# A change to a kernel

A Trainium2 kernel in raw Bass. Each change is traced through the code before it is run; then its result is given, and at the end why.

## The inputs

From the reference program:

~~~python
D_MODEL = 1024
BATCH = 1
SEQ = 512
DEPTH = 1
GRID_W = 64
CTX_LEN = 256
D_MIX = D_MODEL
D_FOURIER = D_MIX // 2
FOURIER_GROUPS = 4
FOURIER_GD = D_FOURIER // FOURIER_GROUPS
D_RG = D_MIX - D_FOURIER
RG_HEADS = 8
RG_HD = D_RG // RG_HEADS
D_IN = D_FOURIER + 2 * D_RG
CONV_W = 4
CONV_PAD_LO = 2
CONV_PAD_HI = CONV_W - 1 - CONV_PAD_LO
RG_C = 8.0
N_EXPERTS = 32
TOP_K = 4
D_FF = D_MODEL
SWIGLU_LIMIT = 7.0
SWIGLU_ALPHA = 1.702
MOE_BLOCK = 256
N_MOD = 6
EPS = 1e-6
kernel_name = 'hybrid_fourier_rglru_moe_dit'
_drawn_inputs = setup_inputs
def setup_inputs(seed: int = 0) -> dict:
    key = jax.random.key(seed)
    ks = jax.random.split(key, 32)
    def nrm(k, shape, scale):
        return jax.random.normal(k, shape, jnp.float32) * scale
    u = jax.random.uniform(ks[14], (DEPTH, 2, D_RG), jnp.float32, 0.9, 0.999)
    a0 = u ** (1.0 / RG_C)
    rg_lam = jnp.log(a0) - jnp.log1p(-a0)
    return {
        'x': nrm(ks[0], (BATCH, SEQ, D_MODEL), 1.0),
        'c': nrm(ks[1], (BATCH, D_MODEL), 1.0),
        'ctx': nrm(ks[2], (BATCH, CTX_LEN, D_MODEL), 1.0),
        'c_ctx': nrm(ks[3], (D_MODEL,), 1.0),
        'w_mod': nrm(ks[4], (DEPTH, D_MODEL, N_MOD * D_MODEL), 0.5 * D_MODEL ** -0.5),
        'b_mod': nrm(ks[5], (DEPTH, N_MOD * D_MODEL), 0.02),
        'g_norm_mix': 1.0 + nrm(ks[6], (DEPTH, D_MODEL), 0.02),
        'g_norm_ffn': 1.0 + nrm(ks[7], (DEPTH, D_MODEL), 0.02),
        'w_in': nrm(ks[8], (DEPTH, D_MODEL, D_IN), D_MODEL ** -0.5),
        'w_fourier': nrm(ks[9], (DEPTH, FOURIER_GROUPS, FOURIER_GD, FOURIER_GD), FOURIER_GD ** -0.5),
        'conv_w': nrm(ks[10], (DEPTH, CONV_W, D_RG), CONV_W ** -0.5),
        'conv_b': nrm(ks[11], (DEPTH, D_RG), 0.02),
        'rg_w_a': nrm(ks[12], (DEPTH, 2, RG_HEADS, RG_HD, RG_HD), RG_HD ** -0.5),
        'rg_b_a': nrm(ks[13], (DEPTH, 2, D_RG), 0.02),
        'rg_w_x': nrm(ks[15], (DEPTH, 2, RG_HEADS, RG_HD, RG_HD), RG_HD ** -0.5),
        'rg_b_x': nrm(ks[16], (DEPTH, 2, D_RG), 0.02),
        'rg_lam': rg_lam,
        'g_out_fourier': 1.0 + nrm(ks[17], (DEPTH, D_FOURIER), 0.02),
        'g_out_rg': 1.0 + nrm(ks[18], (DEPTH, D_RG), 0.02),
        'w_out': nrm(ks[19], (DEPTH, D_MIX, D_MODEL), D_MIX ** -0.5),
        'w_router': nrm(ks[20], (DEPTH, D_MODEL, N_EXPERTS), D_MODEL ** -0.5),
        'b_router': nrm(ks[21], (DEPTH, N_EXPERTS), 0.01),
        'w_gate_up': nrm(ks[22], (DEPTH, N_EXPERTS, D_MODEL, 2 * D_FF), D_MODEL ** -0.5),
        'b_gate_up': nrm(ks[23], (DEPTH, N_EXPERTS, 2 * D_FF), 0.01),
        'w_down': nrm(ks[24], (DEPTH, N_EXPERTS, D_FF, D_MODEL), D_FF ** -0.5),
        'b_down': nrm(ks[25], (DEPTH, N_EXPERTS, D_MODEL), 0.01),
        'g_final': 1.0 + nrm(ks[26], (D_MODEL,), 0.02),
    }
def setup_inputs(seed=0):
    import zlib
    import numpy as np
    out = dict(_drawn_inputs(seed))
    spreads = {}
    factors = {'g_norm_mix': 5.076,
     'g_norm_ffn': 3.339,
     'rg_b_a': 8.0,
     'rg_b_x': 8.0,
     'g_out_fourier': 6.766,
     'g_out_rg': 7.54,
     'b_router': 21.202,
     'b_gate_up': 22.649,
     'b_down': 64.0,
     'g_final': 7.827}
    for name, (base, spread) in spreads.items():
        noise = np.random.default_rng([zlib.crc32(name.encode()), seed]).standard_normal(out[name].shape)
        drawn = base * np.exp(spread * noise) if base else spread * noise
        out[name] = jnp.asarray(drawn.astype(out[name].dtype))
    for name, factor in factors.items():
        out[name] = (out[name] * factor).astype(out[name].dtype)
    return out
~~~

## The kernel

This version passes the check below. Parts that the changes do not touch are left out, as marked.

~~~python
import numpy as np
import concourse.bass as bass
from concourse import mybir
from contextlib import ExitStack
F32 = mybir.dt.float32
F32R = mybir.dt.float32r
BF16 = mybir.dt.bfloat16
I32 = mybir.dt.int32
U32 = mybir.dt.uint32
ALU = mybir.AluOpType
ACT = mybir.ActivationFunctionType
AX = mybir.AxisListType
P = 128
D = 1024
KD = D // P
NL, NC = 512, 256
TL, TC = NL // P, NC // P
DF = 512
DR = 512
GT = DF // P
RT = DR // P
GRID_W = 64
TAPS, PAD_LO = 4, 2
NE, TOPK = 32, 4
FF = 1024
CH = 512
EPS = 1e-6
LIMIT, ALPHA = 7.0, 1.702
RG_C = 8.0
CG = 2
M = P // CG
HF = FF // 2
GW = HF // CG
YW = D // CG
NS = (NL * TOPK - 1) // M
NI = NE + NS
CK = 2
NCH = 12
NGU = 8
NW = 4
NR = 16
OUT_OF_RANGE = 4096
KB = 1024
COLS = {}
_at = 0
for _name, _n in (("c", KD), ("c_ctx", KD), ("g_mix", KD), ("b_shift", KD), ("b_scale", KD),
                  ("conv_w", TAPS * RT), ("conv_b", RT), ("b_a", 2 * RT), ("b_x", 2 * RT),
                  ("lam", 2 * RT), ("g_f", GT), ("g_r", RT)):
    COLS[_name] = (_at, _at + _n)
    _at += _n
NCOL = _at
CST = {}
# ... lines 53 to 57 left out
NCST = _at
def serpentine_order():
    t = np.arange(NL).reshape(NL // GRID_W, GRID_W)
    t[1::2] = t[1::2, ::-1]
    return t.reshape(-1)
def constants():
    p = np.arange(P)
    c = np.zeros((P, NCST), np.float32)
    def put(name, a):
        c[:, CST[name][0]:CST[name][1]] = a
    put("ident", np.eye(P))
    ang = 2 * np.pi * ((p[:, None] * p[None]) % P) / P
    put("cd", np.cos(ang) / np.sqrt(P))
    put("neg_sd", -np.sin(ang) / np.sqrt(P))
    put("ones", 1.0)
    put("slot", p[None] % M)
    put("before", (p[:, None] < p[None]).astype(np.float32))
    put("expert", np.arange(NE)[None])
    put("expert_of_row", np.where((p // NE % CG)[:, None] == np.arange(CG), (p % NE)[:, None], -1))
    put("part", (p // M)[:, None])
    put("index", p[:, None])
    put("eps", EPS)
    put("single", np.arange(NE)[None] + 0.513)
    put("edge", np.array([-1, *range(M, NL, M)])[None])
    put("token", np.stack([np.tile(p[:, None], (1, TL)), np.tile(P * np.arange(TL) - OUT_OF_RANGE, (P, 1))], 2).reshape(P, 2 * TL))
    n = serpentine_order()
    half = n[0:NL // 2]
    ang = 2 * np.pi * ((half[:, None] * n[None]) % NL) / NL
    dft = np.stack([np.cos(ang), np.sin(ang)])
    dft[1, 0] = 1 - 2 * (n % 2)
    return c, (dft / np.sqrt(NL)).astype(np.float32)
def build(nc, x, ctx, w_mod, b_mod, w_in, w_fourier, rg_w_a, rg_w_x, w_out, w_router, b_router,
          wgu, bias_rows, wd, g_norm_ffn, g_final, cols, cst, dft, out):
    h_dram = nc.dram_tensor("h_rows", (NL, D), F32, kind="Internal").ap()
    y_dram = nc.dram_tensor("out_parts", (NL * CG, YW), F32, kind="Internal").ap()
    with ExitStack() as stack:
        base = 16512
        RING = base
        SLOT = [RING + 16 * KB * i for i in range(6)]
        ZA = RING + 96 * KB
        ZB = ZA + 24 * KB
        ZD = ZB + 22 * KB
        ZX = ZD + 32 * KB
        SM = ZX + 16 * KB
        SBUF_END = 229344
        def at(name, shape, off, dt=F32):
            return nc.alloc_sbuf_tensor_at(name, shape, dt, offset=off)
        small_at = [SM]
        def small(name, shape, dt=F32):
            n = int(np.prod(shape[1:])) * mybir.dt.size(dt)
            t = at(name, shape, small_at[0], dt)
            small_at[0] += -(-n // 32) * 32
            assert small_at[0] <= SBUF_END, name
            return t
        ps = stack.enter_context(nc.psum_tensor("ps", [P, 8, 512], F32))
        def sem(name):
            return stack.enter_context(nc.semaphore(name))
        wm_first = [at("wm_0", [P, 2, 2 * D], ZD), at("wm_1", [P, 2, 2 * D], ZD + 16 * KB),
                    at("wm_2", [P, 2, 2 * D], SLOT[3]), at("wm_3", [P, 2, 2 * D], SLOT[4])]
        wm_rest = [at("wm_a", [P, KD, CH], ZD), at("wm_b", [P, KD, CH], ZD + 16 * KB)]
        x_in = at("x_in", [P, TL, D], ZX)
        c_in = at("c_in", [P, TC, D], ZB)
        xs_c = at("xs_c", [P, TC, D], ZB + 8 * KB)
        junk = at("junk", [P, D], ZB + 16 * KB)
        wf = at("wf", [P, GT, P], ZB + 20 * KB)
        xs_l = at("xs_l", [P, TL, D], SLOT[5])
        win = [at(f"win_{i}", [P, KD, CH], SLOT[(4, 1, 2)[i]]) for i in range(3)]
        hT_l = at("hT_l", [P, KD, NL], ZA)
        hT_c = at("hT_c", [P, KD, NC], ZA + 16 * KB)
        hT_l_hi = at("hT_l_hi", [P, KD, NL], SLOT[0], F32R)
        hT_l_lo = at("hT_l_lo", [P, KD, NL], ZA, F32R)
        hT_c_hi = at("hT_c_hi", [P, KD, NC], SLOT[5], F32R)
        hT_c_lo = at("hT_c_lo", [P, KD, NC], ZA + 16 * KB, F32R)
        win_hi = [at(f"win_hi_{i}", [P, KD, P], SLOT[3] + 4 * KB * i, F32R) for i in range(4)]
        win_lo = [at(f"win_lo_{i}", [P, KD, CH], SLOT[(4, 1, 2)[i]], F32R) for i in range(3)]
        gnf = at("gnf", [P, D], SLOT[5] + 12 * KB)
        bc = at("bc", [P, 4, D], ZX)
        mod_rows = at("mod_rows", [2, 2 * D], ZB)
        fold = [at("f_even", [P, GT, NL // 2], SLOT[5]), at("f_odd", [P, GT, NL // 2], SLOT[5] + 4 * KB)]
        upper = at("f_upper", [P, GT, NL // 2], SLOT[5] + 8 * KB)
        dft_sb = at("dft_sb", [P, 2, TL // 2, NL], SLOT[4])
        Y = at("Y", [P, 2, TL // 2, DF], ZA)
        catF = at("catF", [P, GT, NL], SLOT[5])
        NX = PAD_LO + NC + 1 + PAD_LO + NL + 1
        LAT0 = NC + 3
        xp = [at(f"xp_{i}", [P, NX], ZB + 3200 * i) for i in range(2)]
        cv = at("cv", [P, NX - 3], ZB + 6400)
        NB = NC + NL
        xc = at("xc", [P, RT, NB], ZB + 9600)
        gelu = at("gelu", [P, RT, NL], ZA + 16 * KB)
        Am = at("Am", [P, 2, RT, NB], SLOT[0])
        Um = at("Um", [P, 2, RT, NB], SLOT[1] + 8 * KB)
        Rm = at("Rm", [P, RT, NB], SLOT[3])
        Qm = [at(f"Qm_{i}", [P, NB], ZB + 3200 * i) for i in range(2)]
        sqF = at("sqF", [P, GT, NL], ZB + 9600)
        wo = [at("wo_f", [P, GT, D], ZD), at("wo_r", [P, RT, D], ZD + 16 * KB)]
        wo_r_hi = at("wo_r_hi", [P, 2, RT, CH], SLOT[0], F32R)
        wo_r_lo = at("wo_r_lo", [P, RT, D], ZD + 16 * KB, F32R)
        catR = [at("catR_hi", [P, RT, NL], ZA + 16 * KB, F32R), at("catR_lo", [P, 2, RT, NB], SLOT[1] + 8 * KB, F32R)]
        xl = at("xl", [P, TL, D], ZA)
        Fb = at("Fb", [P, TL, D], SLOT[4])
        h_sb = at("h_sb", [P, TL, D], SLOT[4])
        hT2 = [at(f"hT2_{i}", [P, KD, P], SLOT[5] + 4 * KB * i) for i in range(2)]
        junk2 = at("junk2", [P, D], SLOT[5] + 8 * KB)
        RA = ZX
        lg = at("lg", [P, TL, NE], RA)
        ex = at("ex", [P, TL, NE], RA + 512)
        msk = at("msk", [P, TL, NE], RA + 1536)
        gts = at("gts", [P, TL, NE], RA + 2048)
        gtr = at("gtr", [P, TL, NE], RA + 2560)
        mskb = at("mskb", [P, TL, NE], RA + 3072, BF16)
        gtb = at("gtb", [P, TL, NE], RA + 3328, BF16)
        m8 = at("m8", [P, TL, 8], RA + 3584)
        i8 = at("i8", [P, TL, 8], RA + 3712, U32)
        if8 = at("if8", [P, TL, 8], RA + 3840)
        rs8 = at("rs8", [P, 8], RA + 4480)
        chosen = at("chosen", [P, TL, NE, TOPK], RA + 9 * KB)
        lgT = at("lgT", [NE, NL], RA + 5 * KB)
        tokb = at("tokb", [P, 2 * TL], RA + 4 * KB, BF16)
        blocks = at("blocks", [NE, 1], RA + 4640)
        ends = at("ends", [NE, 1], RA + 4672)
        many, n_many, n_single, at_many, at_single, own = [at(n, [NE, NE], RA + 10 * KB + 128 * i)
            for i, n in enumerate(("many", "n_many", "n_single", "at_many", "at_single", "own"))]
        edges = at("edges", [NE, NL // M], RA + 11 * KB)
        keys = at("keys", [NE, NE], RA + 4704)
        later = at("later", [NE, NE], RA + 4832)
        place = at("place", [NE, 4], RA + 4960)
        active = at("active", [NE, NI], RA + 7 * KB)
        table = at("table", [NE, 3 * NI + 2 * NE + 1], RA + 8 * KB)
        ring = at("ring", [P, NR, CK, 2, HF], SLOT[0])
        window = [at(f"window_{i}", [P, CK, 2, HF], w) for i, w in enumerate((ZD, ZD + 8 * KB, ZD + 16 * KB, ZD + 24 * KB))]
        xg = at("xg", [P, D], ZB + 16 * KB)
        bias_raw = at("bias_raw", [P, 3 * CH], ZB + 14 * KB)
        bias_w = at("bias_w", [P, 3 * CH], ZB + 8 * KB, F32R)
        gfin = at("gfin", [P, D], ZX + 8 * KB)
        osb = at("osb", [P, YW], ZB + 20 * KB)
        gb = at("gb", [P, GW], ZX)
        ub = at("ub", [P, GW], ZX + 1 * KB)
        sg = at("sg", [P, GW], ZX + 2 * KB)
        ab = at("ab", [P, GW], ZX + 3 * KB)
        aT = at("aT", [P, 2, GW // P, P], ZX + 4 * KB)
        xT = at("xT", [P, KD, M], ZB + 14 * KB)
        y_sb = at("y_sb", [P, TL, D], SLOT[0])
        o_sb = at("o_sb", [P, TL, D], SLOT[2])
        junk3 = at("junk3", [P, D], SLOT[3])
        wbd_at = small_at[0]
        wbd = small("wbd", [P, 2, 2 * RT, P])
        csb = small("csb", [P, NCST])
        pc = small("pc", [P, NCOL])
        MM = at("MM", [P, GT, 2, P], SLOT[5] + 12 * KB)
        csil = small("csil", [P, KD, 2])
        sh = small("sh", [P, KD, 2])
        sc = small("sc", [P, KD, 2])
        ss = small("ss", [P, 6])
        nsp = small("nsp", [P, 3, 2 * RT])
        sp_t = small("sp_t", [P, 6, 2 * RT])
        rsf = small("rsf", [P, 4, TL])
        wr = small("wr", [P, KD, NE])
        br = small("br", [P, NE])
        beforeb = small("beforeb", [P, P], BF16)
        onesb = small("onesb", [P, P], BF16)
        small_at[0], keep = wbd_at, small_at[0]
        posm = small("posm", [P, TL, NE])
        meta = small("meta", [P, TL, NE, 5], BF16)
        item_e = small("item_e", [P, NI + 2])
        item_o = small("item_o", [P, NI + 2])
        item_i = small("item_i", [P, NI + 2], I32)
        item_p = small("item_p", [P, NI + 1], I32)
        order_i = small("order_i", [P, NE], I32)
        before_i = small("before_i", [P, NE], I32)
        n_items = small("n_items", [P, 1], I32)
        sel = small("sel", [P, TL, P], BF16)
        metab = small("metab", [P, TL, 5], BF16)
        pick = small("pick", [P, P], F32R)
        msb = small("msb", [P, 5])
        idx_n = small("idx_n", [P, 1], I32)
        idx_h = small("idx_h", [P, 1], I32)
        idx_c = small("idx_c", [P, 1], I32)
        table_kept = small("table_kept", [P, 1])
        gate_n = small("gate_n", [P, 1])
        gate_h = small("gate_h", [P, 1])
        assert small_at[0] <= wbd_at + 8 * KB
        small_at[0] = keep
        def col(name):
            a, b = COLS[name]
            return pc[:, a:b]
        def const(name):
            a, b = CST[name]
            return csb[:, a:b]
# ... lines 247 to 254 left out
        names = """ld_cols ld_cst ld_wf ld_ctx ld_x ld_wm0 ld_wm1 ld_wm2 ld_wm3 ld_win0 ld_win1 ld_win2 ld_wbd
            ld_zm0 ld_zm1 ld_bc ld_gnf ld_wo0 ld_wo1 ld_wr ld_bias dve_step act_step
            bias_hi csil_ready mod_done mod_copied mod_turned zeroed t_done t_by_act t_by_dve
            root_in film_ready bf_ready ssq_in xs_ready hl_by_act hl_by_dve
            hc_hi hc_t hc_lo hl_t win_hi_ready win_lo_ready mm_done mm_copied xr_done xr_copied conv_done
            gr_done gelu_done f_done f_upper f_copied gate_mm sig_done z_ready z_done bc_ready y_done y_copied
            dft_done sqF_ready cf_copied ssf_done sp_ready ix_ready a_ready th_ready q_ready w_ready root_ready
            rg_ready sqr_ready ssr_done root_heads rsf_ready catR_hi_ready catR_lo_ready
            wo_hi_ready wo_lo_ready pf_done pf_copied pr_done pr_read x2_ready ssq_ffn rt_ffn lg_copied
            h_ready h_stored blocks_ready begin_done ended_ready items_done ht_done ht_copied lg_done
            tok_picked tok_done m8_ready ex_ready mask_ready pos_done table_ready xg_zero bias_ready
            gate_free lg_turned dve_u slot_used moved_a moved_b meta_done at_done xt_done
            bias_used held g_ready act_ready sel_ready idx_ready cur_ready pick_ready s_sig aT_ready
            xT_ready o_copied gathered scattered ssq_out
            rt_out out_ready stored"""
        S = {n: sem(n) for n in names.split()}
        w_ld = [sem(f"w_loaded_{c}") for c in range(NCH)]
        def load_chunk(sp, c, e, p):
            s = bass.ds((p * NCH + c) & (NR - 1), 1)
            src = wgu[e, c, :, :] if c < NGU else wd[e, c - NGU, :, :]
            sp.dma_start(ring[:, s, :, :, :].rearrange("p s k g n -> p (s k g n)"), src).then_inc(w_ld[c], 16)
        def ring_chunk(c, p):
            return ring[:, bass.ds((p * NCH + c) & (NR - 1), 1), :, :, :].rearrange("p s k g n -> p (s k) g n")
        WBD_ZERO, BC_ZERO, EDGES_ZERO = 1, 2, 3
        ROW_SUMS = (0, 1, 4, 5, 6, 7)
        CHUNKS_A, CHUNKS_B = (0, 1, 2, 3, 4, 5, 8, 9), (6, 7, 10, 11)
        def wait_moved(eng, c, item):
            if c in CHUNKS_A:
                eng.wait_ge(S["moved_a"], len(CHUNKS_A) * item + CHUNKS_A.index(c) + 1)
            else:
                eng.wait_ge(S["moved_b"], len(CHUNKS_B) * item + CHUNKS_B.index(c) + 1)
        def pair(i):
            return ps[:, 2 * i:2 * i + 2, :].rearrange("p b n -> p (b n)")
        TC_U, TU = KD // 2, KD // 2 + KD
        def T_unit(u):
            if u < TC_U:
                return hT_c[:, 2 * u:2 * u + 2, :].rearrange("p k n -> p (k n)")
            return hT_l[:, u - TC_U, :]
        def lg_bank(t):
            return 2 if t == TL - 1 else 0
        def fourier_pair(t):
            return pair((2, 3, 1, 2)[t])
        def win_tile(j):
            i = (1, 2, 0)[j // 4]
            cols_j = slice((j % 4) * P, (j % 4 + 1) * P)
            return win[i][:, :, cols_j], win_hi[j % 4], win_lo[i][:, :, cols_j]
        block = stack.enter_context(nc.Block())
        @block.sync
        def _(sp):
            def load(dst, src, name, n=16):
                sp.dma_start(dst, src).then_inc(S[name], 16)
            load(pc[:, :], cols, "ld_cols")
            load(csb[:, :], cst, "ld_cst")
            load(c_in[:, :, :], rows(ctx), "ld_ctx")
            load(x_in[:, :, :], rows(x), "ld_x")
            for i in range(4):
                load(wm_first[i][:, :, :], wm_v[:, 2 * i:2 * i + 2, 0:2 * D], f"ld_wm{i}")
            load(win[1][:, :, :], win_v[:, :, CH:2 * CH], "ld_win1")
            load(wf[:, :, :], w_fourier.rearrange("g i j -> i g j"), "ld_wf")
            sp.wait_ge(S["zeroed"], BC_ZERO)
            load(bc[0:1, :, :].rearrange("p a d -> p (a d)"), b_mod[2 * D:6 * D].partition_broadcast(1), "ld_bc")
            for i in range(8):
                if i < 2:
                    sp.wait_ge(S["mod_done"], i + 1)
                else:
                    sp.wait_ge(S["z_ready"], i - 1)
                load(wm_rest[i % 2][:, :, :], wm_v[:, :, (4 + i) * CH:(5 + i) * CH], f"ld_zm{i % 2}")
                if i == 1:
                    load(win[2][:, :, :], win_v[:, :, 2 * CH:3 * CH], "ld_win2")
                    sp.wait_ge(S["zeroed"], WBD_ZERO)
                    for a, w in enumerate((rg_w_a, rg_w_x)):
                        v = w.rearrange("d (t s) i j -> s i (d t) j", s=2)
                        for h in range(2):
                            load(wbd[64 * h:64 * h + 64, a, :, 64 * h:64 * h + 64], v[h], "ld_wbd")
                if i == 2:
                    sp.wait_ge(S["mod_done"], 4)
                    load(win[0][:, :, :], win_v[:, :, 0:CH], "ld_win0")
                    load(wr[:, :, :], w_router.rearrange("(k p) e -> p k e", p=P), "ld_wr")
                    load(br[0:NE, 0:1], b_router.rearrange("(e o) -> e o", o=1), "ld_wr")
            sp.wait_ge(S["z_ready"], 7)
            load(wo[0][:, :, :], wo_v[:, 0:4, :], "ld_wo0")
            sp.wait_ge(S["f_done"], GT)
            load(dft_sb[:, 0, :, :], dft[0].rearrange("(m p) n -> p m n", p=P), "ld_wf")
            load(dft_sb[:, 1, :, :], dft[1].rearrange("(m p) n -> p m n", p=P), "ld_wf")
            sp.wait_ge(S["y_done"], 4)
            load(gnf[:, :], g_norm_ffn.partition_broadcast(P), "ld_gnf")
            sp.wait_ge(S["z_ready"], 8)
            load(wo[1][:, :, :], wo_v[:, 4:8, :], "ld_wo1")
            sp.wait_ge(S["dft_done"], GT)
            load(xl[:, :, :], rows(x), "ld_x")
            sp.wait_ge(S["ssf_done"], 1)
            load(bias_raw[:, :], bias_rows, "ld_bias")
            def store_h(t):
                sp.wait_ge(S["h_ready"], t + 1)
                sp.dma_start(h_dram[t * P:(t + 1) * P, :], h_sb[:, t, :]).then_inc(S["h_stored"], 16)
            sp.wait_ge(S["pf_done"], TL)
            load_chunk(sp, 6, 0, 0)
            load_chunk(sp, 7, 0, 0)
            store_h(0)
            store_h(1)
            sp.wait_ge(S["pr_done"], TL)
            for c in range(4):
                load_chunk(sp, c, 0, 0)
            store_h(2)
            store_h(3)
            load_chunk(sp, 4, 0, 0)
            load_chunk(sp, 5, 0, 0)
            sp.wait_ge(S["lg_done"], TL)
            load_chunk(sp, 10, 0, 0)
            load_chunk(sp, 11, 0, 0)
            sp.wait_ge(S["h_stored"], 16 * TL)
            sp.wait_ge(S["gathered"], 16)
            load_chunk(sp, 8, 0, 0)
            load_chunk(sp, 9, 0, 0)
            sp.wait_ge(S["table_ready"], 1)
            n = sp.value_load(n_items[0:1, 0:1], min_val=NE, max_val=NI)
            def last_item_ahead_of(i):
                return sp.value_load(before_i[0:1, bass.ds(i, 1)], min_val=0, max_val=NI)
            def load_expert(i, ahead, ahead_of_last):
                e = sp.value_load(order_i[0:1, bass.ds(i, 1)], min_val=0, max_val=NE - 1)
                for c in range(NCH):
                    if c >= NR - NCH:
                        wait_moved(sp, c - (NR - NCH), ahead)
                    elif ahead_of_last is not None:
                        wait_moved(sp, c + 2 * NCH - NR, ahead_of_last)
                    sp.nop(nofuse=True)
                    sp.wait_ge(w_ld[c], 16 * i)
                    sp.nop(nofuse=True)
                    load_chunk(sp, c, e, i)
            sp.wait_ge(S["scattered"], 16)
            load_expert(1, last_item_ahead_of(1), None)
            with sp.Fori(2, NE) as i:
                last = last_item_ahead_of(i - 1)
                load_expert(i, last_item_ahead_of(i), last)
            load(gfin[:, :], g_final.partition_broadcast(P), "ld_gnf")
            sp.wait_ge(S["gathered"], 16 * (n + 1))
            sp.wait_ge(S["scattered"], 16 * (n + 2))
            for t in range(TL):
                sp.dma_start(y_sb[:, t, :], y_dram.rearrange("(n j) d -> n (j d)", j=CG)[t * P:(t + 1) * P, :]).then_inc(S[f"ld_wm{t}"], 16)
            for t in range(TL):
                sp.wait_ge(S["out_ready"], t + 1)
                sp.dma_start(out[t * P:(t + 1) * P, :], o_sb[:, t, :]).then_inc(S["stored"], 16)
            sp.wait_ge(S["stored"], 16 * TL)
        @block.gpsimd
        def _(pool):
            nc.gpsimd.memset(wbd[:, :, :, :], 0.0).then_inc(S["zeroed"], 1)
            pool.wait_ge(S["ld_cst"], 16)
            nc.gpsimd.tensor_copy(beforeb[:, :], const("before"))
            nc.gpsimd.tensor_copy(onesb[:, :], ones).then_inc(S["bf_ready"], 1)
            pool.wait_ge(S["xs_ready"], TC + TL)
            nc.gpsimd.memset(bc[:, :, :], 0.0).then_inc(S["zeroed"], 1)
            def win_part(j):
                pool.wait_ge(S["win_hi_ready"], j + 1)
                raw, hi, lo = win_tile(j)
                nc.gpsimd.tensor_tensor(lo, raw, hi[:, :, :].bitcast(F32), ALU.subtract).then_inc(S["win_lo_ready"], 1)
            for j in range(4):
                win_part(j)
            pool.wait_ge(S["film_ready"], 1)
            for i in range(2):
                nc.gpsimd.memset(xp[i][:, 0:PAD_LO], 0.0)
                nc.gpsimd.memset(xp[i][:, PAD_LO + NC:PAD_LO + NC + 3], 0.0)
                last = nc.gpsimd.memset(xp[i][:, NX - 1:NX], 0.0)
            last.then_inc(S["zeroed"], 1)
            for k in range(KD):
                pool.wait_ge(S["hc_hi"], k + 1)
                nc.gpsimd.tensor_scalar(hT_c[:, k, :], hT_c[:, k, :], sc[:, k, 1:2], sh[:, k, 1:2], ALU.mult, ALU.add).then_inc(S["hc_t"], 1)
            for k in range(KD):
                pool.wait_ge(S["hc_t"], k + 1)
                last = nc.gpsimd.tensor_tensor(hT_c_lo[:, k, :], hT_c[:, k, :], hT_c_hi[:, k, :].bitcast(F32), ALU.subtract)
            last.then_inc(S["hc_lo"], 1)
            for j in range(4, 12):
                win_part(j)
            for n in range(2 * RT):
                d, t = n // RT, n % RT
                pool.wait_ge(S["a_ready"], n + 1)
                if n == 0:
                    pool.wait_ge(S["conv_done"], RT)
                if n >= 2:
                    pool.wait_ge(S["w_ready"], n - 1)
                nc.gpsimd.tensor_tensor(Qm[n % 2][:, :], Am[:, d, t, :], Am[:, d, t, :], ALU.mult).then_inc(S["q_ready"], 1)
            def wo_part(n):
                pool.wait_ge(S["wo_hi_ready"], n + 1)
                nc.gpsimd.tensor_tensor(wo_r_lo[:, :, n * CH:(n + 1) * CH], wo[1][:, :, n * CH:(n + 1) * CH],
                                        wo_r_hi[:, n, :, :].bitcast(F32), ALU.subtract).then_inc(S["wo_lo_ready"], 1)
# ... lines 439 to 450 left out
            def gather():
                pool.indirect_dma_start(xg[0:M, :], None, h_dram, bass.IndirectOffsetOnAxis(ap=idx_n[0:M, 0:1], axis=0),
                                        bounds_check=last_row, oob_is_err=False).then_inc(S["gathered"], 16)
# ... lines 454 to 473 left out
                        pool.nop(nofuse=True)
                        gather()
                    with pool.If(b == n):
                        scatter(b)
        @block.scalar
        def _(act):
            A = nc.scalar.activation
            def copy_sums(j0, j1):
                for j in range(j0, j1):
                    i = ROW_SUMS[j]
                    act.wait_ge(S["z_done"], j + 1)
                    A(bc[:, i // 2, (i % 2) * CH:(i % 2 + 1) * CH], ps[:, 2 + i % 2, :], ACT.Copy).then_inc(S["bc_ready"], 1)
            def root_heads(i):
                act.wait_ge(S[("ssf_done", "ssr_done")[i]], 1)
                A(rsf[:, 2 + i, :], ps[:, 0, TL * i:TL * (i + 1)], ACT.Sqrt, bias=const("eps"), scale=1.0 / DF).then_inc(S["root_heads"], 1)
            def copy_fourier(t):
                act.wait_ge(S["pf_done"], t + 1)
                A(Fb[:, t, :], fourier_pair(t), ACT.Copy, scale=rsf[:, 0, t:t + 1]).then_inc(S["pf_copied"], 1)
            act.wait_ge(S["ld_cols"], 16)
            a0 = COLS["c"][0]
            A(sp_t[:, 0:2, :].rearrange("p a b -> p (a b)"), pc[:, a0:a0 + 2 * KD], ACT.Sigmoid).then_inc(S["act_step"], 1)
            def norm(t0, t1, src, name):
                act.wait_ge(S[name], 16)
                for t in range(t0, t1):
                    if t:
                        act.wait_ge(S["ssq_in"], t)
                    A(junk[:, :], src[:, t - t0, :], ACT.Square, accum_out=ss[:, t:t + 1]).then_inc(S["ssq_in"], 1)
                act.wait_ge(S["ssq_in"], t1)
                A(ss[:, t0:t1], ss[:, t0:t1], ACT.Sqrt, bias=const("eps"), scale=1.0 / D).then_inc(S["root_in"], 1)
            act.wait_ge(S["ld_cst"], 16)
            norm(0, TC, c_in, "ld_ctx")
            norm(TC, TC + TL, x_in, "ld_x")
            def evac_T(u):
                act.wait_ge(S["t_done"], u + 1)
                A(T_unit(u), ps[:, u % 4, :], ACT.Copy).then_inc(S["t_by_act"], 1)
            for u in range(0, TU, 2):
                evac_T(u)
            def win_part(j):
                if j % 4 == 0:
                    act.wait_ge(S[f"ld_win{(1, 2, 0)[j // 4]}"], 16)
                if j == 0:
                    act.wait_ge(S["mod_done"], 3)
                if j >= 4:
                    act.wait_ge(S[("xr_done", "gr_done")[j // 4 - 1]], j % 4 + 1)
                raw, hi, lo = win_tile(j)
                A(hi[:, :, :], raw, ACT.Copy).then_inc(S["win_hi_ready"], 1)
            for j in range(4):
                win_part(j)
            act.wait_ge(S["film_ready"], 1)
            act.wait_ge(S["t_by_dve"], TU // 2)
            act.wait_ge(S["t_by_act"], TU // 2)
            for k in range(KD):
                A(hT_l_hi[:, k, :], hT_l[:, k, :], ACT.Identity, bias=sh[:, k, 0:1], scale=sc[:, k, 0:1]).then_inc(S["hl_by_act"], 1)
            for k in range(KD):
                A(hT_c_hi[:, k, :], hT_c[:, k, :], ACT.Identity, bias=sh[:, k, 1:2], scale=sc[:, k, 1:2]).then_inc(S["hc_hi"], 1)
            act.wait_ge(S["zeroed"], EDGES_ZERO)
            for t in range(RT):
                act.wait_ge(S["xr_done"], t + 1)
                if t >= 2:
                    act.wait_ge(S["conv_done"], t - 1)
                A(xp[t % 2][:, PAD_LO:PAD_LO + NC], ps[:, t % 2, 0:NC], ACT.Copy)
                A(xp[t % 2][:, NC + 5:NC + 5 + NL], ps[:, 2 + t % 2, :], ACT.Copy).then_inc(S["xr_copied"], 1)
                win_part(4 + t)
            for t in range(RT):
                act.wait_ge(S["gr_done"], t + 1)
                win_part(8 + t)
                A(gelu[:, t, :], ps[:, 4 + t, :], ACT.Gelu_apprx_tanh).then_inc(S["gelu_done"], 1)
            act.wait_ge(S["sp_ready"], 1)
            A(sp_t[:, 2, :], sp_t[:, 1, :], ACT.Exp, scale=-1.0).then_inc(S["sp_ready"], 1)
            for g in range(GT):
                act.wait_ge(S["f_done"], g + 1)
                A(upper[:, g, :], ps[:, 4 + g, NL // 2:], ACT.Copy).then_inc(S["f_upper"], 1)
            for d in range(2):
                for t in range(RT):
                    n = 2 * (RT * d + t)
                    act.wait_ge(S["gate_mm"], n + 1)
                    if d == 1 and t == 0:
                        act.wait_ge(S["root_ready"], RT)
                        act.wait_ge(S["ix_ready"], 2 * RT)
                    A(Rm[:, t, :], pair(n % 2)[:, NC:NC + NB], ACT.Sigmoid,
                      bias=pc[:, COLS["b_a"][0] + RT * d + t:COLS["b_a"][0] + RT * d + t + 1]).then_inc(S["sig_done"], 1)
                    act.wait_ge(S["gate_mm"], n + 2)
                    A(Um[:, d, t, :], pair((n + 1) % 2)[:, NC:NC + NB], ACT.Sigmoid,
                      bias=pc[:, COLS["b_x"][0] + RT * d + t:COLS["b_x"][0] + RT * d + t + 1]).then_inc(S["sig_done"], 1)
                if d == 0:
                    act.wait_ge(S["sp_ready"], 3)
                for t in range(RT):
                    m = RT * d + t
                    act.wait_ge(S["sig_done"], 2 * m + 1)
                    A(Am[:, d, t, :], Rm[:, t, :], ACT.Exp, scale=nsp[:, 0, m:m + 1]).then_inc(S["a_ready"], 1)
                for t in range(RT):
                    m = RT * d + t
                    act.wait_ge(S["a_ready"], m + 1)
                    A(Rm[:, t, :], Rm[:, t, :], ACT.Tanh, scale=nsp[:, 1, m:m + 1]).then_inc(S["th_ready"], 1)
                if d == 1:
                    act.wait_ge(S["ix_ready"], 3 * RT)
                    for g in range(GT):
                        act.wait_ge(S["dft_done"], g + 1)
                        A(sqF[:, g, :], ps[:, 4 + g, :], ACT.Square).then_inc(S["sqF_ready"], 1)
                    for g in range(GT):
                        A(catF[:, g, :], ps[:, 4 + g, :], ACT.Copy, scale=pc[:, COLS["g_f"][0] + g:COLS["g_f"][0] + g + 1]).then_inc(S["cf_copied"], 1)
                    copy_sums(0, 2)
                for t in range(RT):
                    m = RT * d + t
                    act.wait_ge(S["w_ready"], m + 1)
                    A(Rm[:, t, :], Rm[:, t, :], ACT.Sqrt).then_inc(S["root_ready"], 1)
            root_heads(0)
            copy_sums(2, len(ROW_SUMS))
            act.wait_ge(S["rsf_ready"], 1)
            copy_fourier(0)
            copy_fourier(1)
            for t in range(RT):
                act.wait_ge(S["rg_ready"], t + 1)
                A(Um[:, 1, t, NC:], Um[:, 0, t, NC:], ACT.Square).then_inc(S["sqr_ready"], 1)
                A(catR[0][:, t, :], Um[:, 0, t, NC:], ACT.Copy, scale=pc[:, COLS["g_r"][0] + t:COLS["g_r"][0] + t + 1]).then_inc(S["catR_hi_ready"], 1)
            copy_fourier(2)
            copy_fourier(3)
            act.wait_ge(S["ld_bias"], 16)
            A(bias_w[:, :], bias_raw[:, :], ACT.Copy).then_inc(S["bias_hi"], 1)
            root_heads(1)
            act.wait_ge(S["rsf_ready"], 2)
            def square_x2(t):
                act.wait_ge(S["x2_ready"], t + 1)
                if t:
                    act.wait_ge(S["ssq_ffn"], t)
                A(junk2[:, :], xl[:, t, :], ACT.Square, accum_out=ss[:, t:t + 1]).then_inc(S["ssq_ffn"], 1)
            def root_x2(t):
                act.wait_ge(S["ssq_ffn"], t + 1)
                A(rsf[:, 3, t:t + 1], ss[:, t:t + 1], ACT.Sqrt, bias=const("eps"), scale=1.0 / D).then_inc(S["rt_ffn"], 1)
            def copy_hT2(t):
                act.wait_ge(S["ht_done"], 2 * t + 2)
                if t >= 2:
                    act.wait_ge(S["lg_done"], t - 1)
                A(hT2[t % 2][:, :, :].rearrange("p k n -> p (k n)"), pair(2 + t % 2), ACT.Copy).then_inc(S["ht_copied"], 1)
            for t in range(TL - 1):
                square_x2(t)
                root_x2(t)
            copy_hT2(0)
            act.wait_ge(S["ht_done"], 4)
            A(sh[:, :, 0], ps[:, 1, 256:256 + KD], ACT.Copy)
            copy_hT2(1)
            square_x2(3)
            root_x2(3)
            copy_hT2(2)
            copy_hT2(3)
            act.wait_ge(S["m8_ready"], 1)
            for t in range(TL):
                last = A(ex[:, t, :], lg[:, t, :], ACT.Exp, bias=rs8[:, t:t + 1])
            last.then_inc(S["ex_ready"], 1)
            for c in range(NW):
                act.wait_ge(w_ld[c], 16)
                A(window[c][:, :, :, :], ring_chunk(c, 0), ACT.Copy).then_inc(S["moved_a"], 1)
            def copy_aT(h, b):
                act.wait_ge(S["at_done"], 2 * b + 1 + h)
                A(aT[:, h, :, :].rearrange("p i n -> p (i n)"), ps[:, 3, h * GW:(h + 1) * GW], ACT.Copy).then_inc(S["aT_ready"], 1)
            def sigmoid(h, b):
                act.wait_ge(S["g_ready"], 2 * b + 1 + h)
                A(sg[:, :], gb[:, :], ACT.Sigmoid, scale=ALPHA).then_inc(S["s_sig"], 1)
            def move(c, p, b):
                act.wait_ge(w_ld[c], 16 * p + 16)
                act.wait_ge(S["slot_used"], NCH * b + c - NW + 1)
                act.nop(nofuse=True)
                A(window[c % NW][:, :, :, :], ring_chunk(c, p), ACT.Copy).then_inc(S["moved_b"], 1)
            act.wait_ge(S["table_ready"], 1)
            n = act.value_load(n_items[0:1, 0:1], min_val=NE, max_val=NI)
            with act.Fori(0, NI) as b:
                with act.If(b < n):
                    p = act.value_load(item_p[0:1, bass.ds(b, 1)], min_val=0, max_val=NE - 1)
                    A(table_kept[:, :], ones[:, 0:1], ACT.Sigmoid)
                    sigmoid(0, b)
                    move(6, p, b)
                    move(7, p, b)
                    copy_aT(0, b)
                    sigmoid(1, b)
                    move(10, p, b)
                    copy_aT(1, b)
                    move(11, p, b)
            def square_out(t):
                act.wait_ge(S[f"ld_wm{t}"], 32)
                if t:
                    act.wait_ge(S["ssq_out"], t)
                A(junk3[:, :], y_sb[:, t, :], ACT.Square, accum_out=ss[:, t:t + 1]).then_inc(S["ssq_out"], 1)
            def root_out(t):
                act.wait_ge(S["ssq_out"], t + 1)
                A(rsf[:, 1, t:t + 1], ss[:, t:t + 1], ACT.Sqrt, bias=const("eps"), scale=1.0 / D).then_inc(S["rt_out"], 1)
            for t in range(TL):
                square_out(t)
                root_out(t)
        @block.vector
        def _(dve):
            V = nc.vector
            steps = [0]
            def link(ins):
                steps[0] += 1
                ins.then_inc(S["dve_step"], 1)
                dve.wait_ge(S["dve_step"], steps[0])
# ... lines 670 to 676 left out
            def norm(t0, t1, i, src, dst):
                dve.wait_ge(S["root_in"], i + 1)
                link(V.reciprocal(ss[:, t0:t1], ss[:, t0:t1]))
                for t in range(t0, t1):
                    V.tensor_scalar(dst[:, t - t0, :], src[:, t - t0, :], ss[:, t:t + 1], None, ALU.mult).then_inc(S["xs_ready"], 1)
            def evac_T(u):
                dve.wait_ge(S["t_done"], u + 1)
                V.tensor_copy(T_unit(u), ps[:, u % 4, :]).then_inc(S["t_by_dve"], 1)
# ... lines 685 to 707 left out
            for s in range(2):
                last = V.tensor_copy(MM[:, :, s, :], ps[:, 6 + s, :].rearrange("p (g j) -> p g j", g=GT))
            last.then_inc(S["mm_copied"], 1)
            def z_chunk(i):
# ... lines 712 to 714 left out
                W, Z = wm_rest[i % 2], bc[:, i // 2, (i % 2) * CH:(i % 2 + 1) * CH]
# ... lines 716 to 722 left out
            for t in range(RT):
# ... lines 724 to 727 left out
                X = xp[t % 2]
# ... lines 729 to 747 left out
            link(V.scalar_tensor_tensor(q_, q_, 2.0, s_, ALU.mult, ALU.add))
            V.tensor_scalar(nsp[:, 0, :], q_, -RG_C, None, ALU.mult)
            V.tensor_scalar(nsp[:, 1, :], q_, RG_C, None, ALU.mult).then_inc(S["sp_ready"], 1)
            z_chunk(RT + 2)
            def f_fold(g0, g1):
# ... lines 753 to 764 left out
            def y_copy(i):
                dve.wait_ge(S["y_done"], i + 1)
                last = V.tensor_copy(Y[:, i // 2, i % 2, :], ps[:, 4 + i, :])
                if i == 2:
                    link(last)
                    last = V.tensor_copy(Y[0:1, 1, 0, :], ps[0:1, 2, :])
                last.then_inc(S["y_copied"], 1)
            def ix(d):
                for t in range(RT):
                    dve.wait_ge(S["sig_done"], 2 * (RT * d + t) + 2)
                    V.tensor_tensor(Um[:, d, t, :], Um[:, d, t, :], xc[:, t, :], ALU.mult).then_inc(S["ix_ready"], 1)
            def weigh(d):
                for t in range(RT):
                    m = RT * d + t
                    dve.wait_ge(S["q_ready"], m + 1)
                    dve.wait_ge(S["th_ready"], m + 1)
                    V.scalar_tensor_tensor(Rm[:, t, :], Qm[m % 2][:, :], 1.0, Rm[:, t, :], ALU.add, ALU.mult).then_inc(S["w_ready"], 1)
            def drive(d):
                for t in range(RT):
                    m = RT * d + t
                    dve.wait_ge(S["root_ready"], m + 1)
                    V.tensor_tensor(Um[:, d, t, :], Um[:, d, t, :], Rm[:, t, :], ALU.mult).then_inc(S["ix_ready"], 1)
            def scan(d):
                for t in range(RT):
                    a, u = Am[:, d, t, :], Um[:, d, t, :]
                    if t == 0:
                        dve.wait_ge(S["ix_ready"], 2 * RT * (d + 1))
                        if d == 1:
                            dve.wait_ge(S["a_ready"], 2 * RT)
                    if d == 0:
                        link(V.tensor_tensor_scan(u[:, 0:NC], a[:, 0:NC], u[:, 0:NC], 0.0, ALU.mult, ALU.add))
# ... lines 796 to 815 left out
            def rstd_heads(i):
                dve.wait_ge(S["root_heads"], i + 1)
                V.reciprocal(rsf[:, i, :], rsf[:, 2 + i, :]).then_inc(S["rsf_ready"], 1)
# ... lines 819 to 830 left out
            def gated_fourier(t):
                dve.wait_ge(S["pf_copied"], t + 1)
                link(V.tensor_tensor(Fb[:, t, :], Fb[:, t, :], bc[:, 0, :], ALU.mult))
                link(V.tensor_tensor(xl[:, t, :], xl[:, t, :], Fb[:, t, :], ALU.add))
            def residual(t):
                dve.wait_ge(S["pr_done"], t + 1)
                V.scalar_tensor_tensor(Fb[:, t, :], pair(1 + t % 3), rsf[:, 1, t:t + 1], bc[:, 0, :], ALU.mult, ALU.mult).then_inc(S["pr_read"], 1)
                dve.wait_ge(S["pr_read"], t + 1)
                V.tensor_tensor(xl[:, t, :], xl[:, t, :], Fb[:, t, :], ALU.add).then_inc(S["x2_ready"], 1)
            def ffn_norm(t):
                dve.wait_ge(S["rt_ffn"], t + 1)
                link(V.reciprocal(rsf[:, 3, t:t + 1], rsf[:, 3, t:t + 1]))
                V.scalar_tensor_tensor(h_sb[:, t, :], xl[:, t, :], rsf[:, 3, t:t + 1], bc[:, 2, :], ALU.mult, ALU.mult).then_inc(S["h_ready"], 1)
            def move(c, p):
                dve.wait_ge(w_ld[c], 16 * p + 16)
                V.tensor_copy(window[c % NW][:, :, :, :], ring_chunk(c, p)).then_inc(S["moved_a"], 1)
# ... lines 847 to 861 left out
            def pick_slots(b, e):
                return V.scalar_tensor_tensor(sel[:, :, :], const("slot").unsqueeze(1).to_broadcast([P, TL, P]),
                                              item_o[:, bass.ds(b, 1)], posm[:, :, bass.ds(e, 1)].to_broadcast([P, TL, P]),
                                              ALU.add, ALU.is_equal)
            def pick_meta(e):
                return V.tensor_copy(metab[:, :, :], meta[:, :, bass.ds(e, 1), :].rearrange("p t e s -> p t (e s)"))
            def pick_tokens(b, e):
                pick_meta(e)
                pick_slots(b, e).then_inc(S["sel_ready"], 1)
            def pick_expert(b):
                V.tensor_scalar(pick[:, :].rearrange("p (j m) -> p j m", j=CG), const("expert_of_row").unsqueeze(2).to_broadcast([P, CG, M]),
                                item_e[:, bass.ds(b, 1)], None, ALU.is_equal).then_inc(S["pick_ready"], 1)
            def gates_of_rows(v):
                dve.wait_ge(S["meta_done"], v)
                V.tensor_copy(msb[:, :], ps[:, 7, 0:5]).then_inc(S["gate_free"], 1)
                dve.wait_ge(S["gate_free"], v)
                V.tensor_reduce(gate_n[:, :], msb[:, 2:5], AX.X, ALU.add)
            def hold_numbers(v):
                V.scalar_tensor_tensor(idx_h[:, :], idx_n[:, :], float(CG), const("part"), ALU.mult, ALU.add)
                V.tensor_copy(gate_h[:, :], gate_n[:, :]).then_inc(S["held"], 1)
                dve.wait_ge(S["held"], v)
            def numbers(v):
                gates_of_rows(v)
                V.scalar_tensor_tensor(idx_n[:, :], msb[:, 0:1], float(OUT_OF_RANGE), msb[:, 1:2], ALU.add, ALU.add).then_inc(S["idx_ready"], 1)
            def logits(t0, t1):
                V.tensor_scalar(lgT[:, t0 * P:t1 * P], ps[0:NE, lg_bank(t0), t0 * P:t1 * P], br[0:NE, 1:2], None, ALU.add).then_inc(S["lg_copied"], 1)
# ... lines 888 to 915 left out
            def gates():
                dve.wait_ge(S["ex_ready"], 1)
                link(V.tensor_tensor(ex[:, :, :], ex[:, :, :], msk[:, :, :], ALU.mult))
                link(V.tensor_reduce(rs8[:, 4:4 + TL], ex[:, :, :], AX.X, ALU.add))
                link(V.reciprocal(rs8[:, 4:4 + TL], rs8[:, 4:4 + TL]))
                link(V.tensor_tensor(gts[:, :, :], ex[:, :, :], rs8[:, 4:4 + TL].unsqueeze(2).to_broadcast([P, TL, NE]), ALU.mult))
            def split_gates():
                link(V.tensor_copy(meta[:, :, :, 2], gts[:, :, :]))
                link(V.tensor_tensor(gtr[:, :, :], gts[:, :, :], meta[:, :, :, 2], ALU.subtract))
                link(V.tensor_copy(meta[:, :, :, 3], gtr[:, :, :]))
                link(V.tensor_tensor(gts[:, :, :], gtr[:, :, :], meta[:, :, :, 3], ALU.subtract))
                link(V.tensor_copy(meta[:, :, :, 4], gts[:, :, :]))
# ... lines 928 to 986 left out
            def shift_rows(v):
                dve.wait_ge(S["xt_done"], v)
                V.tensor_tensor(xT[:, :, :], ps[:, 4, :].rearrange("p (k m) -> p k m", k=KD), shift_col.to_broadcast([P, KD, M]), ALU.add
                                ).then_inc(S["xT_ready"], 1)
# ... lines 991 to 1011 left out
                    def second(c):
                        dve.wait_ge(S["slot_used"], NCH * b + c - NW + 1)
                        move(c, p)
                    def first_of_next(c):
                        dve.wait_ge(S["slot_used"], NCH * b + NCH + c - NW + 1)
                        move(c, p_next)
# ... lines 1018 to 1040 left out
            def scaled(t):
                dve.wait_ge(S["rt_out"], t + 1)
                link(V.reciprocal(rsf[:, 1, t:t + 1], rsf[:, 1, t:t + 1]))
                V.scalar_tensor_tensor(o_sb[:, t, :], y_sb[:, t, :], rsf[:, 1, t:t + 1], gfin[:, :], ALU.mult, ALU.mult).then_inc(S["out_ready"], 1)
# ... lines 1045 to 1047 left out
        def _(pe):
            MMUL = nc.tensor.matmul
# ... lines 1050 to 1065 left out
            def mod_rows_of(i):
                pe.wait_ge(S[f"ld_wm{i}"], 16)
                for k in (2 * i, 2 * i + 1):
                    for q in range(4):
                        last = MMUL(ps[32 * q:32 * q + 2, 6, :], csil[:, k, :], wm_first[i][:, k % 2, q * CH:(q + 1) * CH],
                                    start=(k == 0), stop=(k == KD - 1))
                last.then_inc(S["mod_done"], 1)
# ... lines 1073 to 1094 left out
            def latents(j, bank, waits=False):
                return project(j, bank, hT_l_hi, hT_l_lo, NL, waits)
            def context(j, bank):
                return project(j, bank, hT_c_hi, hT_c_lo, NC)
# ... lines 1099 to 1107 left out
            for t in range(RT):
                latents(4 + t, 4 + t).then_inc(S["gr_done"], 1)
            for g in range(GT):
                pe.wait_ge(S["gelu_done"], g + 1)
                latents(8 + g, 4 + g).then_inc(S["f_done"], 1)
# ... lines 1113 to 1127 left out
            def z_sum(j, i):
                if j >= 2:
                    pe.wait_ge(S["bc_ready"], j - 1)
                pe.wait_ge(S["z_ready"], i + 1)
                MMUL(ps[:, 2 + i % 2, :], ones, bc[:, i // 2, (i % 2) * CH:(i % 2 + 1) * CH], start=True, stop=True).then_inc(S["z_done"], 1)
# ... lines 1133 to 1135 left out
            for s in range(2):
                for m in range(TL // 2):
                    for g in range(GT):
                        last = MMUL(ps[:, 4 + 2 * s + m, g * P:(g + 1) * P], fold[s][:, g, m * P:(m + 1) * P], MM[:, g, s, :],
                                    start=True, stop=True)
# ... lines 1141 to 1144 left out
            pe.wait_ge(S["ld_wf"], 48)
            for g in range(GT):
                for s in range(2):
                    for m in range(TL // 2):
# ... lines 1149 to 1154 left out
            def sum_rows(j0, j1):
                for j in range(j0, j1):
                    z_sum(j, ROW_SUMS[j])
            sum_rows(0, 2)
            def square_sums(i, sq, name):
                for t in range(TL):
                    for g in range(GT):
                        last = MMUL(ps[:, 0, TL * i + t:TL * i + t + 1], sq(g, t), ones[:, 0:1], start=(g == 0), stop=(g == GT - 1))
                last.then_inc(S[name], 1)
            def project_fourier(t):
                for n in range(2):
                    for k in range(GT):
                        last = MMUL(fourier_pair(t)[:, n * CH:(n + 1) * CH], catF[:, k, t * P:(t + 1) * P], wo[0][:, k, n * CH:(n + 1) * CH],
                                    start=(k == 0), stop=(k == GT - 1))
                last.then_inc(S["pf_done"], 1)
            def project_recurrent(t):
# ... lines 1171 to 1184 left out
                last.then_inc(S["pr_done"], 1)
            pe.wait_ge(S["sqF_ready"], GT)
            square_sums(0, lambda g, t: sqF[:, g, t * P:(t + 1) * P], "ssf_done")
            pe.wait_ge(S["cf_copied"], GT)
            pe.wait_ge(S["ld_wo0"], 16)
            project_fourier(0)
# ... lines 1191 to 1216 left out
            def route(t):
                pe.wait_ge(S["ht_copied"], t + 1)
                for k in range(KD):
                    last = MMUL(ps[0:NE, lg_bank(t), t * P:(t + 1) * P], wr[:, k, :], hT2[t % 2][:, k, :], start=(k == 0), stop=(k == KD - 1))
                last.then_inc(S["lg_done"], 1)
            def shift_columns():
                pe.wait_ge(S["z_ready"], 4)
                for k in range(KD):
                    MMUL(ps[:, 1, 256 + k:257 + k], bc[:, 1, k * P:(k + 1) * P], ones[:, 0:1], start=True, stop=True)
            def route_shift():
                for k in range(KD):
                    MMUL(ps[0:NE, 0, 3 * P:3 * P + 1], wr[:, k, :], shift_col[:, k, :], start=(k == 0), stop=(k == KD - 1))
            def turn_logits(t0, t1):
                pe.wait_ge(S["lg_copied"], 1 + (t0 == TL - 1))
                for t in range(t0, t1):
                    last = nc.tensor.transpose(ps[:, 1, t * NE:(t + 1) * NE], lgT[:, t * P:(t + 1) * P], ident[0:NE, 0:NE])
                last.then_inc(S["lg_turned"], 1)
# ... lines 1234 to 1256 left out
            def slots_meta(v):
                pe.wait_ge(S["sel_ready"], v)
                for t in range(TL):
                    last = MMUL(ps[:, 7, 0:5], sel[:, t, :], metab[:, t, :], start=(t == 0), stop=(t == TL - 1))
                last.then_inc(S["meta_done"], 1)
# ... lines 1262 to 1267 left out
            def rows_to_channels(v):
                pe.wait_ge(S["gathered"], v)
                pe.nop(nofuse=True)
                for k in range(KD):
                    last = nc.tensor.transpose(ps[:, 4, k * M:(k + 1) * M], xg[0:M, k * P:(k + 1) * P], ident[0:M, 0:M])
                last.then_inc(S["xt_done"], 1)
# ... lines 1274 to 1278 left out
            def bias(bank):
                return MMUL(ps[:, bank, :], pick[:, :], bias_w[:, bank * CH:(bank + 1) * CH], start=True, stop=False)
# ... lines 1281 to 1330 left out
_PERM = serpentine_order()
def expert_biases(b_gate_up, b_down):
    gu = np.asarray(b_gate_up)[0].reshape(NE, 2, 2, CG, GW).transpose(3, 0, 2, 1, 4).reshape(CG, NE, 2 * CH)
    dn = np.asarray(b_down)[0].reshape(NE, CG, YW).transpose(1, 0, 2)
    rows = np.concatenate([gu, dn], axis=2).reshape(CG * NE, 3 * CH)
    return np.ascontiguousarray(np.concatenate([rows, rows]))
def gate_up_chunks(w):
    v = np.asarray(w)[0].reshape(NE, NGU // 2, CK, P, 2, 2, HF)
    return np.ascontiguousarray(v.transpose(0, 5, 1, 3, 2, 4, 6)).reshape(NE, NGU, P, CK * 2 * HF)
def down_chunks(w):
    v = np.asarray(w)[0].reshape(NE, NCH - NGU, CK, P, D)
    return np.ascontiguousarray(v.transpose(0, 1, 3, 2, 4)).reshape(NE, NCH - NGU, P, CK * D)
def kernel(x, c, ctx, c_ctx, w_mod, b_mod, g_norm_mix, g_norm_ffn, w_in, w_fourier, conv_w,
# ... lines 1344 to 1363 left out
    args = [nc.dram_tensor(f"in_{k}", v.shape, mybir.dt.from_np(v.dtype), kind="ExternalInput").ap()
            for k, v in arrays.items()]
    out = nc.dram_tensor("out_rows", (NL, D), F32, kind="ExternalOutput").ap()
# ... lines 1367 to 1372 left out
~~~

## The check

Each version is built for the chip and then run in the instruction-level simulator with its race detector on. The run must end, and the outputs must be finite and agree with the reference within bounds. A version can fail by a data race, a semaphore race, a deadlock, NaN or inf, wrong values, a read of memory that it has not written, or a refusal by the build. The simulator fills memory that was never written with NaN and refuses most reads of bytes that still belong to an earlier tile.

## Change 1, to the kernel above

~~~diff
--- before.py
+++ after.py
@@ -149,7 +149,7 @@
         Um = at("Um", [P, 2, RT, NB], SLOT[1] + 8 * KB)
         Rm = at("Rm", [P, RT, NB], SLOT[3])
         Qm = [at(f"Qm_{i}", [P, NB], ZB + 3200 * i) for i in range(2)]
-        sqF = at("sqF", [P, GT, NL], ZB + 9600)
+        sqF = at("sqF", [P, GT, NL], SLOT[4] + 8 * KB)
         wo = [at("wo_f", [P, GT, D], ZD), at("wo_r", [P, RT, D], ZD + 16 * KB)]
         wo_r_hi = at("wo_r_hi", [P, 2, RT, CH], SLOT[0], F32R)
         wo_r_lo = at("wo_r_lo", [P, RT, D], ZD + 16 * KB, F32R)
@@ -561,18 +561,17 @@
                     m = RT * d + t
                     act.wait_ge(S["sig_done"], 2 * m + 1)
                     A(Am[:, d, t, :], Rm[:, t, :], ACT.Exp, scale=nsp[:, 0, m:m + 1]).then_inc(S["a_ready"], 1)
-                for t in range(RT):
-                    m = RT * d + t
-                    act.wait_ge(S["a_ready"], m + 1)
-                    A(Rm[:, t, :], Rm[:, t, :], ACT.Tanh, scale=nsp[:, 1, m:m + 1]).then_inc(S["th_ready"], 1)
                 if d == 1:
-                    act.wait_ge(S["ix_ready"], 3 * RT)
                     for g in range(GT):
                         act.wait_ge(S["dft_done"], g + 1)
                         A(sqF[:, g, :], ps[:, 4 + g, :], ACT.Square).then_inc(S["sqF_ready"], 1)
                     for g in range(GT):
                         A(catF[:, g, :], ps[:, 4 + g, :], ACT.Copy, scale=pc[:, COLS["g_f"][0] + g:COLS["g_f"][0] + g + 1]).then_inc(S["cf_copied"], 1)
                     copy_sums(0, 2)
+                for t in range(RT):
+                    m = RT * d + t
+                    act.wait_ge(S["a_ready"], m + 1)
+                    A(Rm[:, t, :], Rm[:, t, :], ACT.Tanh, scale=nsp[:, 1, m:m + 1]).then_inc(S["th_ready"], 1)
                 for t in range(RT):
                     m = RT * d + t
                     act.wait_ge(S["w_ready"], m + 1)
~~~

### Trace

1. Hunks, in order.
 - `sqF` moves from `ZB + 9600` to `SLOT[4] + 8 * KB`, with shape, dtype and name unchanged.
 - In the activation stream the d=1 Tanh loop moves behind the `sqF`, `catF` and `copy_sums(0, 2)` block.
 - `act.wait_ge(S["ix_ready"], 3 * RT)` disappears. Touched: PSUM banks 2 to 7; `dft_done`, `sqF_ready`, `cf_copied`, `bc_ready`, `th_ready`.

2. New home of `sqF`. It takes 4*512*4 = 8 KiB, at RING+72 KiB to RING+80 KiB. `dft_sb` takes 2*2*512*4 = 8 KiB at SLOT[4], ending at RING+72 KiB, so the two only touch. `Rm` is 4*768*4 = 12 KiB in SLOT[3] and ends before SLOT[4].

3. Earlier owners of those bytes. Can `win[0]` or `win_lo[0]` still be read? The readers of `win_lo[0]` are `latents(8 + g, 4 + g)`, counted by `f_done`; `win[0]` is read before that, by `win_part` on ACT and Pool, and PE waits for `win_lo_ready` before each of those `latents`. The sync queue waits `f_done` 4 before loading `dft_sb`, and PE waits `ld_wf` 48 before the transform. `sqF` is written after `dft_done` g+1, hence after those reads. `wm_3` is older still. This side is ordered.

4. Later owner. `Fb[:, 2, :]` and `Fb[:, 3, :]` lie exactly over `sqF`. PE reads `sqF` in `square_sums(0, ...)`, which raises `ssf_done`. The activation engine waits for that in `root_heads(0)`, before `copy_fourier(2)`. `Fb[:, 0, :]` and `Fb[:, 1, :]` cover only `dft_sb`, dead after `dft_done` 4. No overlap in time.

5. Moved Tanh. For d=1, t=0, m=4, it waits `a_ready` 5 and rewrites `Rm[:, 0, :]`; for t=3, m=7, it waits `a_ready` 8. The Exp reads precede it. `weigh(1)` waits `th_ready` 5 to 8, and Sqrt waits `w_ready` 5 to 8, so values keep their order.

6. Could the move close a cycle? ACT now needs `dft_done` 4 and `z_done` 2 before Tanh. `z_done` 1 and 2 need `z_ready` 1 and 2, which are early. `dft_done` presumably follows `y_copy`; were that behind `weigh(1)` on the vector queue, a hang would result. The vector call order is in left-out lines. The printed lines show no such cycle.

7. PSUM. The d=1 sigmoid reads of banks 0 to 3 precede the moved block on ACT, as before. The Square and Copy reads of banks 4 to 7 keep `dft_done`; `copy_sums` keeps `z_done`. All operands are fp32 on ScalarE from PSUM, which is legal. No new bank access appears.

8. What else leaned on the removed wait? Count 12 of `ix_ready` consists of `ix(0)` 4, `drive(0)` 4 and `ix(1)` 4. It said that `ix(1)` had finished reading `xc`. The old chain was: `ix_ready` 12, then `sqF_ready` 4, then `ssf_done`, then the sync queue's `sp.wait_ge(S["ssf_done"], 1)` and `load(bias_raw[:, :], bias_rows, "ld_bias")`.

9. Bytes of that load. `bias_raw` is 3*512*4 = 6144 B at ZB+14336 to ZB+20480. `xc` spans ZB+9600 to ZB+21888, with 3072 B per t. The load covers the end of t=1 (from ZB+12672), all of t=2 (ZB+15744 to 18816), and the start of t=3. `ix(1)` reads these as `xc[:, t, :]` in `V.tensor_tensor(Um[:, d, t, :], Um[:, d, t, :], xc[:, t, :], ALU.mult)`.

10. Does another chain order them? After the change, `ssf_done` needs the ACT sigmoids, `dft_done` and PE. ACT's remaining `ix_ready` wait is 8, which covers only `ix(0)` and `drive(0)`. `ix(1)` waits for `sig_done`, which ACT raises, but nothing printed flows back from `ix(1)`. Sync also waits `z_ready` 8 and `dft_done` 4. These would cover `ix(1)` only if `z_chunk(7)` or the last `y_copy` stood behind it on the vector queue; that sequence is left out. `scan(0)` is long work on that queue and may delay `ix(1)`.

11. `bias_w` at ZB+8192 to ZB+14336 also crosses `xc`. Its ACT write follows `rg_ready` 4, after the d=1 recurrence has used its inputs. That one closes; the DMA write does not.

12. Weighing. The new `sqF` place is sound. The dropped wait was also the only printed edge keeping the `bias_raw` DMA off `xc`, and the Trainium skill page "Trainium Architecture — The Big Picture" says engines synchronize only through semaphores. The expected first failure is a race between the `bias_raw` load and the vector reads of `xc[:, 1:4, :]`, unless the unseen vector order happens to cover it. A hang through `weigh(1)` ranks lower.

Verdict before the run: it fails with a data race (chance of passing: 36 in 100).

### Result

The version failed with a data race.

~~~text
RaceCondition: Single-core race (core 0)
WRITE(bias_raw_143) without proper synchronization with prior op READ(xc_89) which is DVE instruction #194, but this WRITE is only synchronized with DVE instructions through #192. The current op is SDMA packets on HWDGE queue of SP (qSPDynamicHW) engines 0,1,2,3,4,5,6,7,8,9,10,11,12,13,14,15 (#33 on engine 0).
Prior Instruction I-1720 : DVE TensorTensor wait:S[sig_done]>=12 out=[dt.float32@Um_92_set+3840:[[6144, 128], [1, 768]]] in=[dt.float32@Um_92_set+3840:[[6144, 128], [1, 768]], dt.float32@xc_89_set+768:[[3072, 128], [1, 768]]] op=AluOpType.mult  update:S[ix_ready]++1
Current Instruction I-243 :  SP DMACopy wait:S[ssf_done]>=1 out=[dt.float32@bias_raw_143_set:[[1536, 128], [1, 1536]]] in=[dt.float32@in_bias_rows_set:[[1536, 128], [1, 1536]]] queue=qSPDynamicHW mode=Copy oob_is_err=True cce_op=AluOpType.bypass single_packet=False ant_dge_precooked=True  update:S[ld_bias]+=16
~~~

## Trying a fix

Steps 8 to 10 found it: prior READ I-1720, DVE #194, waiting `sig_done` 12, is `ix(1)` at t=1; I-243, SP, is the `bias_raw` load, ordered only through DVE #192. Its queue needs `ix_ready` 12 itself, leaving ACT's order changed.

~~~diff
--- before.py
+++ after.py
@@ -344,4 +344,5 @@
             load(xl[:, :, :], rows(x), "ld_x")
             sp.wait_ge(S["ssf_done"], 1)
+            sp.wait_ge(S["ix_ready"], 3 * RT)
             load(bias_raw[:, :], bias_rows, "ld_bias")
             def store_h(t):
~~~

Count 12 is `ix(0)`, `drive(0)` and `ix(1)`, so the load follows every `xc` read. The increments of `drive(1)` come after the counted ones on the same queue and do not race. `ix(1)` needs only sigmoids that precede the moved block, so no cycle shows. The load was issued after `ssf_done`, so `dft_done` 4 was reached before Tanh. What remains is another hidden dependence in left-out lines, such as one on the later Tanh. Chance of passing: 86 in 100.

The patched version passed the check.

The run confirms that count 12 of `ix_ready` closes the race and that no hang follows; the patched version was not run on a chip. The patch cures the fault and keeps both moves. It gives up the SP queue's freedom to pass `ix(1)`, for this load and those behind it. "`ix(1)` needs only sigmoids" is too narrow: DVE order also puts `ix(0)` and `drive(0)` before it.

## Why change 1 failed

Before the change, `act.wait_ge(S["ix_ready"], 3 * RT)` protected the load at second hand: it stood ahead of the `sqF` squares, and so ahead of `ssf_done`. It looked spare once `sqF` had left `xc`.

The deciding rule, from the Trainium skill's page "Trainium Architecture — The Big Picture", is that engines synchronize only through semaphores and unsynced access to the same memory is a real hazard. On a chip (not run) an early bias load could replace `xc` values before `ix(1)` multiplies them.

The trace in hindsight. Steps 8 to 10 decided it and hold: the dropped wait, the overlapping bytes and the missing path back from `ix(1)`.

Two doubts rested on left-out lines. Step 10 allowed that `z_chunk(7)` or the last `y_copy` might stand behind `ix(1)`; the message settles that neither covers it. Step 6 left open a hang through `weigh(1)`; the patched version keeps the moved Tanh and passes, so there is none. That pass also agrees with steps 2 to 4 on the new place of `sqF`, and with step 11 on `bias_w`.

To carry over. When a wait is dropped, as here after the buffer that it guarded was moved, list every access on any queue, DMA loads included, whose semaphore chain ran through that wait. Where such an access conflicts on any bytes with the operations that the wait counted, or with earlier work that the wait also showed complete, inside the moved buffer's old place or outside it, check that another chain still orders the two.
